# A change to a kernel

A Trainium2 kernel in raw Bass. Each change is traced through the code before it is run; then its result is given, and at the end why.

## The inputs

From the reference program:

~~~python
D_MODEL = 1024
BATCH = 1
SEQ = 1024
DEPTH = 1
PLE_DIM = 256
D_POOL = D_MODEL // 2
POOL_WINDOWS = (2, 4, 8, 16)
N_POOL_GROUPS = len(POOL_WINDOWS)
POOL_GROUP_DIM = D_POOL // N_POOL_GROUPS
SB_HEADS = 8
SB_HEAD_DIM = 64
D_SB = SB_HEADS * SB_HEAD_DIM
Q_BLOCK = 128
D_FF = ((8 * D_MODEL // 3 + 255) // 256) * 256
D_IN = D_POOL + 3 * D_SB + 2 * D_MODEL
RMS_EPS = 1e-6
A_HEADS = 8
A_HEAD_DIM = 64
A_WIDTH = A_HEADS * A_HEAD_DIM
DECAY_LORA = 64
ICLR_LORA = 64
DECAY_SCALE = 0.6065306597
GN_EPS = 64e-5
B_HEADS = 8
QK_NOPE_DIM = 64
QK_ROPE_DIM = 32
V_HEAD_DIM = 64
Q_LORA_RANK = 256
KV_LORA_RANK = 128
B_WIDTH = B_HEADS * V_HEAD_DIM
ROPE_THETA = 10000.0
NORM_EPS = 1e-6
N_BRANCHES = 2
SHIFT_COLS = 3 * A_WIDTH + DECAY_LORA + ICLR_LORA
IN_COLS = SHIFT_COLS + A_WIDTH + Q_LORA_RANK + KV_LORA_RANK + QK_ROPE_DIM + B_WIDTH + N_BRANCHES * D_MODEL
_drawn_inputs = setup_inputs
def setup_inputs(seed=0):
    out = dict(first_inputs(seed))
    for name, value in second_inputs(seed + 1).items():
        if name != "x":
            out[name + "_2"] = value
    return out
def setup_inputs(seed=0):
    import zlib
    import numpy as np
    out = dict(_drawn_inputs(seed))
    spreads = {}
    factors = {'pool_scale': 3.754,
     'norm_ple': 8.0,
     'b_gate_2': 8.0,
     'k_k_2': 48.2,
     'gn_bias_2': 57.728,
     'g_q_2': 8.0,
     'g_kv_2': 7.702,
     'w0_2': 3.371,
     'w_decay_up_2': 6.325,
     'w_iclr_up_2': 2.88,
     'k_a_2': 8.0,
     'gn_gain_2': 8.0}
    for name, (base, spread) in spreads.items():
        noise = np.random.default_rng([zlib.crc32(name.encode()), seed]).standard_normal(out[name].shape)
        drawn = base * np.exp(spread * noise) if base else spread * noise
        out[name] = __import__('jax').numpy.asarray(drawn.astype(out[name].dtype))
    for name, factor in factors.items():
        out[name] = (out[name] * factor).astype(out[name].dtype)
    return out
~~~

## The kernel

This version passes the check below. Parts that the changes do not touch are left out, as marked.

~~~python
from contextlib import ExitStack
import numpy as np
import concourse.bass as bass
from concourse import mybir
F32 = mybir.dt.float32
F32R = mybir.dt.float32r
I32 = mybir.dt.int32
ACT = mybir.ActivationFunctionType
ALU = mybir.AluOpType
AX = mybir.AxisListType
P = 128
D = 1024
S = 1024
# ... lines 14 to 20 stand in the diff
PAIRS = 4
HD = 64
FF = 2816
FF_TILES = FF // P
FF_CHUNKS = (8, 8, 6)
assert sum(FF_CHUNKS) == FF_TILES
GN_EPS = 64e-5
DECAY = 0.6065306597
CH = 64
NC = HALF // CH
LEVELS = 5
ROPE = 32
ROPE_THETA = 10000.0
MLA_SCALE = (HD + ROPE) ** -0.5
ROUND = 1.5 * 2.0 ** 23
TWO_PI = (6.28125, 1.93500518798828125e-3, 3.0199159819e-07)
PI_BELOW = 3.1415925
CONST = {}
_at = 0
for _name, _width in (("ident", P), ("mean", P), ("headsum", P),
                      ("sb_mask", P), ("mla_mask", P), ("pair_ident", HD), ("strict_t", HD), ("strict", HD),
                      ("incl_t", HD), ("lev0", HD), ("lev0_t", HD), ("lev1", HD), ("lev2", HD), ("lev3", HD),
                      ("lev4", HD), ("lev5", HD), ("rope_sum", P), ("pool_count", 64), ("reset", HALF),
                      ("rope", 8)):
    CONST[_name] = (_at, _at + _width)
    _at += _width
N_CONST = _at
VEC = {}
_at = 0
for _name, _width in (("norm_mix", 8), ("norm_ffn", 8), ("norm_ple", 8), ("norm_final", 8), ("pool_scale", 4),
                      ("g_pre", 8), ("g_post", 8), ("b_gate", 16), ("mu", 13), ("w0", 4), ("a0", 4), ("k_k", 4),
                      ("k_a", 4), ("r_k", 4), ("gn_gain", 4), ("gn_bias", 4), ("g_q", 2), ("g_kv", 1)):
    VEC[_name] = _at
    _at += _width
N_VEC = _at
BLK = {"pool": 0}
TILE = {"pool": 0}
def _stage(name, after, blocks, tiles):
    BLK[name] = BLK[after] + blocks
    TILE[name] = TILE[after] + tiles
_stage("sb", "pool", 4, 4)
_stage("merge", "sb", 16, 16)
_stage("out", "merge", 24, 32)
_stage("ffn", "out", 8, 8)
_stage("ple", "ffn", 2 * FF_TILES + KT * len(FF_CHUNKS), 2 * FF_TILES + KT * len(FF_CHUNKS))
_stage("mla", "ple", 16, 16)
_stage("rwkv", "mla", 4 + 2 * 4, 4 + 5 * 4)
_stage("merge2", "rwkv", 2 + 4 * 8, 2 + 10 * 4)
_stage("out2", "merge2", 8, 16)
_stage("end", "out2", 8, 8)
class Core:
    def __init__(self, nc, ctx):
        self.nc, self.ctx, self.sems = nc, ctx, {}
        self.ahead, self.half = {}, {}
    def sem(self, name):
        if name not in self.sems:
            self.sems[name] = self.ctx.enter_context(self.nc.semaphore(name))
        return self.sems[name]
    def at(self, name, offset, shape, dt=F32):
        return self.nc.alloc_sbuf_tensor_at(name, [P, *shape], dt, offset=offset)
def layout(nc, ctx):
    k = Core(nc, ctx)
    kb = 1024
    W = 16512
    K = W + 24 * kb
    H = K + 10 * kb
# ... lines 87 to 92 left out
    k.const = k.at("const", K, [N_CONST])
    k.vec = k.at("vec", V + 12 * kb, [N_VEC])
    k.one = k.at("one", V + 12 * kb + 4 * N_VEC, [1])
    k.h_hi = k.at("h_hi", H, [KT, S], F32R)
    k.h_lo = k.at("h_lo", H + 32 * kb, [KT, S], F32R)
    k.x = k.at("x_res", X, [KT, S])
    k.inv = k.at("inv", V, [S])
    k.tmp0 = k.at("tmp0", V + 4 * kb, [S])
    k.tmp1 = k.at("tmp1", V + 8 * kb, [S])
    k.tmp = [k.tmp0, k.tmp1]
    k.sq = [k.tmp0, k.tmp1]
    k.sq_ple = [k.at(f"sq_ple{n}", C + (24 + 4 * n) * kb, [S]) for n in range(2)]
    k.sumsq = k.at("sumsq", C + 56 * kb, [S])
    k.std = k.at("std", C + 60 * kb, [S])
    k.u_pad = k.at("u_pad", X, [16 + S])
    k.win = [k.at(f"win{n}", X + (n + 1) * 4160, [16 + S]) for n in range(2)]
    k.pooled = k.at("pooled", X + 3 * 4160, [S])
    k.ya_hi = k.at("ya_hi", C, [4, S], F32R)
    k.ya_lo = k.at("ya_lo", C + 16 * kb, [4, S], F32R)
    k.yb_hi = k.at("yb_hi", C + 32 * kb, [4, S], F32R)
    k.yb_lo = k.at("yb_lo", C + 48 * kb, [4, S], F32R)
    k.sb_q = [k.at(f"sb_q{h}", X + 4 * h * kb, [S]) for h in range(2)]
    k.sb_k = k.at("sb_k", X + 8 * kb, [S])
    k.sb_v = k.at("sb_v", X + 12 * kb, [KT, P])
    k.sb_a = k.at("sb_a", X + 16 * kb, [2, S])
    k.sb_f = k.at("sb_f", X + 24 * kb, [2, S])
    k.sb_vt = k.at("sb_vt", V + 4 * kb, [S])
    k.sb_o = k.at("sb_o", V + 4 * kb, [KT, P])
    k.sb_at = k.at("sb_at", V + 8 * kb, [2, HALF])
    k.merged = k.at("merged", X, [KT, S])
    k.x_again = k.at("x_again", C, [KT, S])
    k.hid_hi = k.at("hid_hi", C, [SUB, S], F32R)
    k.hid_lo = k.at("hid_lo", C + 32 * kb, [SUB, S], F32R)
    k.p_raw = k.at("p_raw", C + 16 * kb, [2, S])
    k.p_hi = k.at("p_hi", C, [2, S], F32R)
    k.p_lo = k.at("p_lo", C + 8 * kb, [2, S], F32R)
    k.cq_hi = k.at("cq_hi", X, [2, S], F32R)
    k.cq_lo = k.at("cq_lo", X + 8 * kb, [2, S], F32R)
    k.ckv_hi = k.at("ckv_hi", X + 16 * kb, [1, S], F32R)
    k.ckv_lo = k.at("ckv_lo", X + 20 * kb, [1, S], F32R)
    k.trig = k.at("trig", X + 24 * kb, [S])
    k.inv_q = k.at("inv_q", X + 28 * kb, [S])
    k.inv_kv = k.at("inv_kv", C, [S])
    k.mla_k = k.at("mla_k", C + 4 * kb, [S])
    k.mla_q = k.at("mla_q", C + 8 * kb, [S])
    k.mla_v = k.at("mla_v", C + 12 * kb, [2, KT, HD])
    k.mla_p = k.at("mla_p", C + 16 * kb, [2, S])
    k.mla_o = k.at("mla_o", C + 24 * kb, [KT, P])
    k.mla_gate = k.at("mla_gate", C + 28 * kb, [S])
    k.mla_vt = k.at("mla_vt", V + 4 * kb, [S])
    k.mla_out = k.at("mla_out", C + 32 * kb, [4, S])
    k.mla_pt = k.at("mla_pt", V + 8 * kb, [2, HALF])
    k.latent = k.at("latent", C + 32 * kb, [3, S])
    k.latent_sq = k.at("latent_sq", C + 44 * kb, [3, S])
    k.latent_std = k.at("latent_std", C + 56 * kb, [2, S])
    k.pos = k.at("pos", V + 4 * kb, [S], I32)
    k.angle = k.at("angle", V + 8 * kb, [S])
    k.turns = k.at("turns", X + 16 * kb, [S])
    k.pe_raw = k.at("pe_raw", X + 20 * kb, [S])
# ... lines 152 to 157 stand in the diff
    at = X + 3 * 4128
    k.rw_z = k.at("rw_z", at, [S])
    k.rw_sg = k.at("rw_sg", at + 4 * kb, [S])
    k.rw_b = k.at("rw_b", at + 8 * kb, [S])
    k.rw_kk = k.at("rw_kk", at + 12 * kb, [S])
    k.rw_centred = k.at("rw_centred", at + 16 * kb, [HALF])
    k.rw_s = k.at("rw_s", at + 18 * kb, [HD])
    k.rw_pc = k.at("rw_pc", at + 18 * kb + 256, [S // CH])
    assert at + 18 * kb + 320 <= C
    k.rw_up = k.at("rw_up", K + 4 * N_CONST + 32, [P])
    k.rw_d = k.at("rw_d", V + 4 * kb, [S])
    k.rw_e = k.at("rw_e", V + 8 * kb, [S])
    k.rw_t = [k.at(f"rw_t{n}", V + (4 + 2 * n) * kb, [HALF]) for n in range(3)]
    k.gate_out = k.at("gate_out", V + 4 * kb, [S])
    k.rw_rstd = k.at("rw_rstd", V + 10 * kb, [HALF])
    k.rw_l = k.at("rw_l", C, [S])
    k.rw_wdad = k.at("rw_wdad", C + 4 * kb, [S])
    k.rw_out = k.at("rw_out", C + 8 * kb, [2, HALF])
    at = C + 12 * kb
    for name in ("rp", "kkp", "bq", "kq", "be", "ke", "rkv"):
        k.ahead[name] = [k.at(f"rw_{name}{g}", at + 2 * g * kb, [NC, HD]) for g in range(2)]
        at += 4 * kb
    for name in ("lt", "akt", "xm", "xt", "t1", "arbt", "arkt", "kkp_tm", "v_tm", "be_tm", "ke_tm", "akv"):
        k.half[name] = k.at(f"rw_{name}", at, [NC, HD])
        at += 2 * kb
    assert at <= V
    for name, room in (("w1_t", "lt"), ("u0", "xm"), ("u", "t1"), ("s", "akt"), ("y", "akv")):
        k.half[name] = k.half[room]
    k.back = [k.at(f"back{n}", at, [S]) for n, at in enumerate([X + 4 * n * kb for n in (0, 1, 2, 5, 6)] + [C, C + 4 * kb])]
    k.yb2_hi, k.yb2_lo, k.ya2_hi, k.ya2_lo = (k.at(name, H + 16 * n * kb, [PAIRS, S], F32R)
                                              for n, name in enumerate(("yb2_hi", "yb2_lo", "ya2_hi", "ya2_lo")))
    k.x1_again = k.at("x1_again", C, [KT, S])
    k.dps = nc.alloc_psum_tensor("dps", [P, 2, S], F32)
    k.aps = nc.alloc_psum_tensor("aps", [P, 4, HALF], F32)
    return k
def const(k, name, lo=0, hi=P):
    a, b = CONST[name]
    return k.const[lo:hi, a:b]
def vec(k, name, n):
    return k.vec[:, bass.ds(n + VEC[name], 1)] if not isinstance(n, int) else k.vec[:, VEC[name] + n:VEC[name] + n + 1]
def one(t, n):
    return t[:, n, :] if isinstance(n, int) else t[:, bass.ds(n, 1), :].rearrange("p a t -> p (a t)")
def dense(k, pe, blk, slot, sub, rhs_hi, rhs_lo, n_k, pair, use, done, rows=P, ready=None,
          first=True, last=True):
    pe.wait_ge(k.sem("w_split"), blk + 1)
    if first:
        pe.wait_ge(k.sem(f"pair{pair}_out"), use + 1)
    for t in range(n_k):
        if ready is not None:
            pe.wait_ge(k.sem(ready[0]), ready[1] + t + 1)
        for n, (w, x) in enumerate(((k.w_hi, rhs_hi), (k.w_hi, rhs_lo), (k.w_lo, rhs_hi))):
            for h in range(2):
                mm = k.nc.tensor.matmul(k.dps[0:rows, pair, h * HALF:(h + 1) * HALF], w[:, slot, sub + t, 0:rows],
                                        x(t)[:, h * HALF:(h + 1) * HALF],
                                        start=first and t == 0 and n == 0, stop=last and t == n_k - 1 and n == 2)
    if done is not None:
        mm.then_inc(k.sem(done), 1)
def dense_part(k, pe, blk, slot, pair, use, done, lo, hi):
    if lo == 0:
        pe.wait_ge(k.sem("w_split"), blk + 1)
        pe.wait_ge(k.sem(f"pair{pair}_out"), use + 1)
    for n in range(lo, hi):
        t, h = n // 6, n % 2
        w, x = ((k.w_hi, k.h_hi), (k.w_hi, k.h_lo), (k.w_lo, k.h_hi))[n % 6 // 2]
        mm = k.nc.tensor.matmul(k.dps[:, pair, h * HALF:(h + 1) * HALF], w[:, slot, t, :], x[:, t, h * HALF:(h + 1) * HALF],
                                start=n < 2, stop=n >= 6 * KT - 2, skip_group_check=True)
    if hi == 6 * KT:
        mm.then_inc(k.sem(done), 1)
def stat(k, pe, norm):
    pe.wait_ge(k.sem("sumsq_done"), KT * (norm + 1) + 2)
    for h in range(2):
        mm = k.nc.tensor.matmul(k.aps[:, h, :], const(k, "mean"), k.sumsq[:, h * HALF:(h + 1) * HALF],
                                start=True, stop=True)
    mm.then_inc(k.sem("stat_done"), 1)
def fixed_wait(k, act):
    act.wait_ge(k.sem("vec_loaded"), 16)
def split_act(k, act, n, gain=None, src=None):
    src = k.x if src is None else src
    scale = 1.0 if gain is None else vec(k, gain, n)
    if not isinstance(n, int):
        fixed_wait(k, act)
    k.nc.scalar.activation(one(k.h_hi, n), one(src, n), ACT.Copy, scale=scale).then_inc(k.sem("h_hi_done"), 1)
def split_dve(k, dve, fill, n, gain=None, src=None):
    src = k.x if src is None else src
    dve.wait_ge(k.sem("h_hi_done"), n + (KT * fill + 1))
    if gain is None:
        ins = k.nc.vector.tensor_tensor(one(k.h_lo, n), one(src, n), one(k.h_hi, n).bitcast(F32), ALU.subtract)
    else:
        ins = k.nc.vector.scalar_tensor_tensor(one(k.h_lo, n), one(src, n), vec(k, gain, n),
                                               one(k.h_hi, n).bitcast(F32), ALU.mult, ALU.subtract)
    ins.then_inc(k.sem("h_lo_done"), 1)
def square_wait(k, act, norm, n):
    act.wait_ge(k.sem("sumsq_done"), n + (KT * norm + 1))
def square_act(k, act, norm, n, sq, waited=False):
    if not waited:
        square_wait(k, act, norm, n)
    if not isinstance(n, int) and not waited:
        fixed_wait(k, act)
    k.nc.scalar.activation(sq, one(k.x, n), ACT.Square).then_inc(k.sem("sq_done"), 1)
def sumsq_begin(k, dve, norm):
    if norm:
        dve.wait_ge(k.sem("stat_done"), norm)
    k.nc.vector.memset(k.sumsq[:, :], 0.0).then_inc(k.sem("sumsq_zero"), 1)
    dve.wait_ge(k.sem("sumsq_zero"), norm + 1)
def sumsq_dve(k, dve, norm, n, sq):
    dve.wait_ge(k.sem("sumsq_done"), n + (KT * norm + 2))
    dve.wait_ge(k.sem("sq_done"), n + (KT * norm + 1))
    k.nc.vector.tensor_tensor(k.sumsq[:, :], k.sumsq[:, :], sq, ALU.add).then_inc(k.sem("sumsq_done"), 1)
def inv_act(k, act, norm):
    act.wait_ge(k.sem("stat_done"), norm + 1)
    k.nc.scalar.activation(k.std[:, :], k.aps[:, 0:2, :].rearrange("p a b -> p (a b)"), ACT.Sqrt,
                           bias=EPS).then_inc(k.sem("std_done"), 1)
def inv_dve(k, dve, norm):
    dve.wait_ge(k.sem("std_done"), norm + 1)
    k.nc.vector.reciprocal(k.inv[:, :], k.std[:, :]).then_inc(k.sem("inv_done"), 1)
    dve.wait_ge(k.sem("inv_done"), norm + 1)
def rows(x):
    return lambda t: x[:, t, :]
def entry_act(k, act, x_t):
    for q in range(4):
        act.dma_start(k.x[:, 2 * q:2 * q + 2, :], x_t[:, 2 * q:2 * q + 2, :]).then_inc(k.sem(f"x_loaded{q}"), 16)
    act.wait_ge(k.sem("vec_loaded"), 16)
    for n in range(KT):
        if n % 2 == 0:
            act.wait_ge(k.sem(f"x_loaded{n // 2}"), 16)
# ... lines 283 to 288 stand in the diff
    for n in range(KT):
        split_dve(k, dve, 0, n, "norm_mix")
        sumsq_dve(k, dve, 0, n, k.sq[n % 2][:, :])
    inv_dve(k, dve, 0)
def pool_pe(k, pe):
    for g in range(POOL_GROUPS):
        dense(k, pe, BLK["pool"] + g, g % 2, 0, rows(k.h_hi), rows(k.h_lo), KT, g % 2, g // 2, "blk_done",
              ready=("h_lo_done", 0) if g == 0 else None)
        if g == 0:
            pe.wait_ge(k.sem("const_loaded"), 16)
            stat(k, pe, 0)
def pool_dve(k, dve):
    v = k.nc.vector
    dve.wait_ge(k.sem("const_loaded"), 16)
    v.memset(k.u_pad[:, 0:16], 0.0).then_inc(k.sem("u_zero"), 1)
    sums = 0
    for g, w in enumerate(WINDOWS):
        dve.wait_ge(k.sem("blk_done"), BLK["pool"] + g + 1)
        if g == 0:
            dve.wait_ge(k.sem("inv_done"), 1)
            dve.wait_ge(k.sem("u_zero"), 1)
        v.tensor_tensor(k.u_pad[:, 16:], k.dps[:, g % 2, :], k.inv[:, :], ALU.mult).then_inc(k.sem(f"pair{g % 2}_out"), 1)
        dve.wait_ge(k.sem(f"pair{g % 2}_out"), g // 2 + 2)
        src, reach, step = k.u_pad, 1, 1
        while step < w:
            dst = k.win[0] if src is not k.win[0] else k.win[1]
            v.tensor_tensor(dst[:, reach:], src[:, reach:], src[:, reach - step:16 + S - step],
                            ALU.add).then_inc(k.sem("win_done"), 1)
            sums += 1
            dve.wait_ge(k.sem("win_done"), sums)
            src, step = dst, 2 * step
            reach += step
        if g:
            dve.wait_ge(k.sem("pool_hi_done"), g)
        a = CONST["pool_count"][0] + 16 * g
        v.tensor_tensor(k.pooled[:, 0:16], src[:, 16:32], k.const[:, a:a + 16], ALU.mult).then_inc(k.sem("head_done"), 1)
        v.scalar_tensor_tensor(k.pooled[:, 16:], src[:, 32:], 1.0 / w, k.u_pad[:, 32:], ALU.mult,
                               ALU.subtract).then_inc(k.sem("body_done"), 1)
        dve.wait_ge(k.sem("head_done"), g + 1)
        v.tensor_tensor(k.pooled[:, 0:16], k.pooled[:, 0:16], k.u_pad[:, 16:32], ALU.subtract).then_inc(k.sem("pooled_done"), 1)
        dve.wait_ge(k.sem("pool_hi_done"), g + 1)
        v.tensor_tensor(k.ya_lo[:, g, :], k.pooled[:, :], k.ya_hi[:, g, :].bitcast(F32),
                        ALU.subtract).then_inc(k.sem("pool_lo_done"), 1)
def pool_act(k, act):
    for g in range(POOL_GROUPS):
        act.wait_ge(k.sem("body_done"), g + 1)
        act.wait_ge(k.sem("pooled_done"), g + 1)
        k.nc.scalar.activation(k.ya_hi[:, g, :], k.pooled[:, :], ACT.Copy).then_inc(k.sem("pool_hi_done"), 1)
UNITS = [(0, b) for b in range(KT)] + [(1, b) for b in range(KT - 1, -1, -1)]
N_UNITS = len(UNITS)
TURNS = [(u, first, min(4, b + 1 - first)) for u, (h, b) in enumerate(UNITS) for first in range(0, b + 1, 4)]
N_TURNS = len(TURNS)
UNIT_END = [max(g for g, t in enumerate(TURNS) if t[0] == u) for u in range(N_UNITS)]
HEAD_END = [max(g for g, t in enumerate(TURNS) if UNITS[t[0]][0] == h) for h in range(2)]
def unit_turns(u):
    return [g for g, t in enumerate(TURNS) if t[0] == u]
def sb_z(k, u):
    return k.aps[:, 2 * (u % 2):2 * (u % 2) + 2, :].rearrange("p a b -> p (a b)")
def sb_turned(k, g):
    return k.dps[:, 1 - g % 2, 0:HALF]
def sb_sums(k, h):
    return k.dps[:, 1 - h, HALF:]
# ... lines 351 to 356 stand in the diff
        dense(k, pe, blk + 1, 1, 0, rows(k.h_hi), rows(k.h_lo), KT, 1, use, "blk_done")
        dense(k, pe, blk + 2, 0, 0, rows(k.h_hi), rows(k.h_lo), KT, 0, use + 1, "blk_done")
        def scores(u):
            h, b = UNITS[u]
            if u >= 2:
                pe.wait_ge(k.sem("sb_beta_done"), i * N_UNITS + (u - 1))
            for lo in range(0, (b + 1) * P, HALF):
# ... lines 364 to 370 stand in the diff
            pe.wait_ge(k.sem("sb_a_done"), i * N_UNITS + (u + 1))
            if g >= 2:
                pe.wait_ge(k.sem("sb_at_done"), i * N_TURNS + (g - 1))
            for t in range(n):
                mm = k.nc.tensor.transpose(sb_turned(k, g)[:, t * P:(t + 1) * P], k.sb_a[:, u % 2, (first + t) * P:(first + t + 1) * P], ident)
            mm.then_inc(k.sem("sb_t_done"), 1)
        def values(g):
            u, first, n = TURNS[g]
            h, b = UNITS[u]
            pe.wait_ge(k.sem("sb_at_done"), i * N_TURNS + (g + 1))
            for t in range(n):
                mm = mul(sb_sums(k, h)[:, b * HD:(b + 1) * HD], k.sb_at[:, g % 2, t * P:(t + 1) * P],
                         k.sb_v[:, first + t, h * HD:(h + 1) * HD], start=g in (0, HEAD_END[0] + 1) and t == 0,
                         stop=first + t == b, skip_group_check=True)
            mm.then_inc(k.sem("sb_pv_done"), 1)
        pe.wait_ge(k.sem("pair0_out"), use + 2)
        pe.wait_ge(k.sem("pair1_out"), use + 2)
        pe.wait_ge(k.sem("sb_y_done"), i + 1)
        scores(0)
        pe.wait_ge(k.sem("pair0_out"), use + 3)
        for b in range(KT):
            mm = k.nc.tensor.transpose(k.aps[:, 2 + b // 4, (b % 4) * P:(b % 4 + 1) * P], k.sb_vt[:, b * P:(b + 1) * P], ident)
        mm.then_inc(k.sem("sb_vtr_done"), 1)
        pe.wait_ge(k.sem("sb_v_done"), i + 1)
        scores(1)
        for s in range(2, N_UNITS + 2):
            if s < N_UNITS:
                scores(s)
            for g in unit_turns(s - 2):
                turn(g)
                if g:
                    values(g - 1)
        values(N_TURNS - 1)
        pe.wait_ge(k.sem("pool_lo_done"), POOL_GROUPS)
        pe.wait_ge(k.sem("sb_o_done"), i * 2 + 1)
        dense(k, pe, blk + 3, 1, 0, lambda t: one(k.ya_hi, i), lambda t: one(k.ya_lo, i), 1, 1, use + 1, "blk_done")
        pe.wait_ge(k.sem("sb_o_done"), i * 2 + 2)
        for b in range(KT):
            mm = k.nc.tensor.transpose(k.aps[:, b // 4, b % 4 * P:(b % 4 + 1) * P], k.sb_o[:, b, :], ident)
        mm.then_inc(k.sem("sb_ot_done"), 1)
def sb_dve(k, dve):
    v = k.nc.vector
    v.memset(k.zero[:, :], 0.0)
    v.memset(k.sb_q[0][HD:P, :], 0.0)
    v.memset(k.sb_q[1][0:HD, :], 0.0).then_inc(k.sem("sb_pad_done"), 1)
    dve.wait_ge(k.sem("sb_pad_done"), 1)
    dve.sem_inc(k.sem("sb_y_done"), 1)
    with dve.Fori(0, PAIRS) as i:
        blk, use = i * 4 + BLK["sb"], i * 2 + TILE["sb"] // 2
        dve.wait_ge(k.sem("blk_done"), blk + 1)
        for h, head in enumerate(HEADS):
            ins = v.scalar_tensor_tensor(k.sb_q[h][head, :], k.dps[head, 0, :], HD ** -0.5, k.inv[head, :], ALU.mult, ALU.mult)
        ins.then_inc(k.sem("pair0_out"), 1)
        dve.wait_ge(k.sem("blk_done"), blk + 2)
        v.tensor_tensor(k.sb_k[:, :], k.dps[:, 1, :], k.inv[:, :], ALU.mult).then_inc(k.sem("pair1_out"), 1)
        dve.wait_ge(k.sem("blk_done"), blk + 3)
        v.tensor_tensor(k.sb_vt[:, :], k.dps[:, 0, :], k.inv[:, :], ALU.mult).then_inc(k.sem("pair0_out"), 1)
        for u in range(N_UNITS):
            w = (UNITS[u][1] + 1) * P
# ... lines 430 to 441 left out
        v.tensor_tensor(one(k.yb_lo, i), k.aps[:, 0:2, :].rearrange("p a b -> p (a b)"), one(k.yb_hi, i).bitcast(F32),
                        ALU.subtract).then_inc(k.sem("sb_y_done"), 1)
def sb_act(k, act):
    a = k.nc.scalar
    def copy(i, g):
# ... lines 447 to 450 left out
        a.activation(k.sb_at[:, g % 2, 0:n * P], sb_turned(k, g)[:, 0:n * P], ACT.Copy).then_inc(k.sem("sb_at_done"), 1)
    def take(i, h):
        act.wait_ge(k.sem("sb_pv_done"), i * N_TURNS + (HEAD_END[h] + 1))
        a.activation(k.sb_o[:, :, h * HD:(h + 1) * HD], sb_sums(k, h).rearrange("p (a b) -> p a b", a=KT), ACT.Copy).then_inc(k.sem("sb_o_done"), 1)
    with act.Fori(0, PAIRS) as i:
        act.wait_ge(k.sem("sb_vtr_done"), i + 1)
        for s in range(N_UNITS + 2):
            if s < N_UNITS:
                z, w = sb_z(k, s), (UNITS[s][1] + 1) * P
# ... lines 460 to 463 left out
            if s == 0:
                a.activation(k.sb_v[:, :, :].rearrange("p a b -> p (a b)"), k.aps[:, 2:4, :].rearrange("p a b -> p (a b)"),
                             ACT.Copy).then_inc(k.sem("sb_v_done"), 1)
# ... lines 467 to 478 left out
        a.activation(one(k.ya_hi, i), k.dps[:, 1, :], ACT.Copy, scale=vec(k, "pool_scale", i)).then_inc(k.sem("sb_ya_hi_done"), 1)
        act.wait_ge(k.sem("sb_ot_done"), i + 1)
        fixed_wait(k, act)
        a.activation(one(k.yb_hi, i), k.aps[:, 0:2, :].rearrange("p a b -> p (a b)"), ACT.Copy).then_inc(k.sem("sb_yb_hi_done"), 1)
# ... lines 483 to 569 left out
    before, blk, tile = 0, BLK["ffn"], TILE["ffn"]
    for c, n in enumerate(FF_CHUNKS):
        yield c, n, before, blk, tile, blk + 2 * n, tile + 2 * n
        before, blk, tile = before + n, blk + 2 * n + KT, tile + 2 * n + KT
def ffn_pe(k, pe):
    for c, n_f, before, blk, tile, blk_d, tile_d in ffn_places():
# ... lines 576 to 586 left out
    for c, n_f, before, blk, tile, blk_d, tile_d in ffn_places():
# ... lines 588 to 610 left out
def ffn_act(k, act):
    a = k.nc.scalar
    for c, n_f, before, blk, tile, blk_d, tile_d in ffn_places():
        with act.Fori(0, n_f) as i:
# ... lines 615 to 618 left out
            a.activation(one(k.hid_hi, i), k.tmp1[:, :], ACT.Copy).then_inc(k.sem("hid_hi_done"), 1)
# ... lines 620 to 654 left out
def ple_act(k, act, p_t):
# ... lines 656 to 659 left out
    for t in range(2):
        a.activation(k.p_hi[:, t, :], k.p_raw[:, t, :], ACT.Copy).then_inc(k.sem("p_hi_done"), 1)
# ... lines 662 to 690 left out
def latent_pe(k, pe):
    b = BLK["mla"]
    mul = k.nc.tensor.matmul
# ... lines 694 to 699 left out
    for h in range(2):
        mm = mul(k.aps[:, h, :], const(k, "rope_sum", HD, P), k.pe_raw[HD:P, h * HALF:(h + 1) * HALF], start=True, stop=True)
    mm.then_inc(k.sem("pe_sum_done"), 1)
    pe.wait_ge(k.sem("latent_sq_done"), 1)
    for h in range(2):
        mm = mul(k.aps[:, 2 + h, :], const(k, "mean"), k.latent_sq[:, 2, h * HALF:(h + 1) * HALF], start=True, stop=True)
# ... lines 706 to 708 left out
    for h in range(2):
        for n in range(2):
            mm = mul(k.aps[:, h, :], const(k, "mean"), k.latent_sq[:, n, h * HALF:(h + 1) * HALF], start=n == 0, stop=n == 1)
    mm.then_inc(k.sem("latent_stat_done"), 1)
def latent_dve(k, dve):
    v = k.nc.vector
    r = CONST["rope"][0]
    col = lambda n: k.const[:, r + n:r + n + 1]
# ... lines 717 to 741 left out
    v.reciprocal(k.inv_kv[:, :], k.latent_std[:, 0, :]).then_inc(k.sem("latent_inv_done"), 1)
    dve.wait_ge(k.sem("latent_hi_done"), 1)
    v.scalar_tensor_tensor(k.ckv_lo[:, 0, :], k.latent[:, 2, :], vec(k, "g_kv", 0), k.ckv_hi[:, 0, :].bitcast(F32),
                           ALU.mult, ALU.subtract).then_inc(k.sem("latent_lo_done"), 1)
    for n in range(2):
        dve.wait_ge(k.sem("latent_hi_done"), n + 2)
        v.scalar_tensor_tensor(k.cq_lo[:, n, :], k.latent[:, n, :], vec(k, "g_q", n), k.cq_hi[:, n, :].bitcast(F32),
                               ALU.mult, ALU.subtract).then_inc(k.sem("latent_lo_done"), 1)
    dve.wait_ge(k.sem("latent_std_done"), 2)
    v.reciprocal(k.inv_q[:, :], k.latent_std[:, 1, :]).then_inc(k.sem("latent_inv_done"), 1)
    dve.wait_ge(k.sem("latent_inv_done"), 2)
def latent_act(k, act):
    a = k.nc.scalar
    act.wait_ge(k.sem("angle_done"), 8)
    a.activation(k.trig[:, :], k.angle[:, :], ACT.Sin).then_inc(k.sem("sin_done"), 1)
    act.wait_ge(k.sem("pair1_out"), LATENT_USE + 2)
    a.activation(k.latent_sq[:, 2, :], k.latent[:, 2, :], ACT.Square).then_inc(k.sem("latent_sq_done"), 1)
    act.wait_ge(k.sem("pe_sum_done"), 1)
    a.activation(k.mla_k[HD:P, :], k.aps[HD:P, 0:2, :].rearrange("p a b -> p (a b)"), ACT.Copy).then_inc(k.sem("pe_key_done"), 1)
    a.activation(k.ckv_hi[:, 0, :], k.latent[:, 2, :], ACT.Copy, scale=vec(k, "g_kv", 0)).then_inc(k.sem("latent_hi_done"), 1)
    for n in range(2):
        act.wait_ge(k.sem(f"pair{n}_out"), LATENT_USE + 3)
        a.activation(k.latent_sq[:, n, :], k.latent[:, n, :], ACT.Square).then_inc(k.sem("latent_sq_done"), 1)
        a.activation(k.cq_hi[:, n, :], k.latent[:, n, :], ACT.Copy, scale=vec(k, "g_q", n)).then_inc(k.sem("latent_hi_done"), 1)
    for n, (bank, width) in enumerate(((2, 128), (0, 256))):
        act.wait_ge(k.sem("latent_stat_done"), n + 1)
        a.activation(k.latent_std[:, n, :], k.aps[:, bank:bank + 2, :].rearrange("p a b -> p (a b)"), ACT.Sqrt, bias=EPS,
                     scale=D / width).then_inc(k.sem("latent_std_done"), 1)
MLA_USE0 = LATENT_USE + 2
MLA_USES = 5
MLA_USE1 = LATENT_USE + 2
GROUPS = [(b, g, min(4, b + 1 - g)) for b in range(KT) for g in range(0, b + 1, 4)]
N_GROUPS = len(GROUPS)
def mla_pe(k, pe):
    mla_queries_pe(k, pe, 0, 0)
    mla_keys_pe(k, pe, 0, 0)
    with pe.Fori(0, PAIRS - 1) as i:
        mla_pair_pe(k, pe, i, False)
    mla_pair_pe(k, pe, PAIRS - 1, True)
def mla_block(i):
    return i * 2 + (BLK["mla"] + 4)
def mla_use(i, h):
    return i * MLA_USES + (MLA_USE0 + 2 * h)
def mla_queries_pe(k, pe, i, h):
    if h == 0:
        pe.wait_ge(k.sem("latent_lo_done"), 3)
    dense(k, pe, mla_block(i), 0, 3 * h, rows(k.cq_hi), rows(k.cq_lo), 2, 0, mla_use(i, h), "mla_proj_done")
def mla_keys_pe(k, pe, i, h):
    dense(k, pe, mla_block(i), 0, 3 * h + 2, rows(k.ckv_hi), rows(k.ckv_lo), 1, 0, mla_use(i, h) + 1, "blk_done" if h else "mla_proj_done")
def mla_pair_pe(k, pe, i, end):
    mul, ident = k.nc.tensor.matmul, const(k, "ident")
    for h in range(2):
        def scores(b):
            n = i * 16 + (8 * h + b + 1)
            r = b % 2
            if b >= 2:
                pe.wait_ge(k.sem("mla_exp_done"), n - 2)
            for lo in range(0, (b + 1) * P, HALF):
                hi = min(lo + HALF, (b + 1) * P)
# ... lines 801 to 807 stand in the diff
            c = i * 2 * N_GROUPS + (N_GROUPS * h + g)
            pe.wait_ge(k.sem("mla_exp_done"), i * 16 + (8 * h + b + 1))
            if g:
                pe.wait_ge(k.sem("mla_pt_done"), c)
            for t in range(n):
                mm = k.nc.tensor.transpose(k.dps[:, 1, t * P:(t + 1) * P], k.mla_p[:, b % 2, (first + t) * P:(first + t + 1) * P], ident)
            mm.then_inc(k.sem("mla_t_done"), 1)
        def values(g):
            b, first, n = GROUPS[g]
            pe.wait_ge(k.sem("mla_pt_done"), i * 2 * N_GROUPS + (N_GROUPS * h + g + 1))
            for t in range(n):
                mm = mul(k.dps[:, 1, HALF + b * HD:HALF + (b + 1) * HD], k.mla_pt[:, g % 2, t * P:(t + 1) * P],
                         k.mla_v[:, h, first + t, :], start=g == 0 and t == 0, stop=first + t == b, skip_group_check=True)
            mm.then_inc(k.sem("mla_pv_done"), 1)
        def ahead(step):
            if h == 0:
                step(k, pe, i, 1)
# ... lines 825 to 836 stand in the diff
        pe.wait_ge(k.sem("mla_v_done"), i * 2 + (h + 1))
        if h:
            pe.wait_ge(k.sem("mla_o_done"), i * 2 + 1)
        g = 0
        for s in range(2, KT + 2):
            if s < KT:
                scores(s)
            elif s == KT:
                ahead(mla_queries_pe)
            else:
                ahead(mla_keys_pe)
            while g < N_GROUPS and GROUPS[g][0] == s - 2:
                turn(g)
                if g:
                    values(g - 1)
                g += 1
        values(N_GROUPS - 1)
        if h == 0:
            dense(k, pe, mla_block(i) + 1, 1, 0, rows(k.h_hi), rows(k.h_lo), KT, 0, i * MLA_USES + (MLA_USE0 + 4), "blk_done")
    pe.wait_ge(k.sem("mla_o_done"), i * 2 + 2)
    for b in range(KT):
        mm = k.nc.tensor.transpose(k.aps[:, 2 + b // 4, b % 4 * P:(b % 4 + 1) * P], k.mla_o[:, b, :], ident)
    mm.then_inc(k.sem("mla_yt_done"), 1)
def mla_dve(k, dve):
    dve.sem_inc(k.sem("mla_out_done"), 1)
    mla_proj_dve(k, dve, 0, 0)
    with dve.Fori(0, PAIRS - 1) as i:
        mla_pair_dve(k, dve, i, False)
    mla_pair_dve(k, dve, PAIRS - 1, True)
def mla_proj_dve(k, dve, i, h):
    v = k.nc.vector
    use = mla_use(i, h)
    dve.wait_ge(k.sem("mla_proj_done"), i * 3 + (2 * h + 1))
    v.tensor_tensor(k.mla_q[:, :], k.dps[:, 0, :], k.inv_q[:, :], ALU.mult).then_inc(k.sem("pair0_out"), 1)
    dve.wait_ge(k.sem("pair0_out"), use + 2)
    v.tensor_tensor(k.mla_q[HD:P, :], k.mla_q[HD:P, :], k.trig[HD:P, :], ALU.mult).then_inc(k.sem("mla_q_done"), 1)
    if h:
        dve.wait_ge(k.sem("blk_done"), mla_block(i) + 1)
    else:
        dve.wait_ge(k.sem("mla_proj_done"), i * 3 + 2)
    v.tensor_tensor(k.mla_k[0:HD, :], k.dps[0:HD, 0, :], k.inv_kv[0:HD, :], ALU.mult).then_inc(k.sem("mla_k_done"), 1)
    v.tensor_tensor(k.mla_vt[HD:P, :], k.dps[HD:P, 0, :], k.inv_kv[HD:P, :], ALU.mult).then_inc(k.sem("pair0_out"), 1)
def mla_pair_dve(k, dve, i, end):
    v = k.nc.vector
    for h in range(2):
        for b in range(KT):
            n = i * 16 + (8 * h + b + 1)
            r = b % 2
            dve.wait_ge(k.sem("mla_s_done"), n)
            v.tensor_reduce(k.mla_max[:, r, 0:1], k.aps[:, 2 * r:2 * r + 2, :].rearrange("p a b -> p (a b)")[:, 0:(b + 1) * P],
                            AX.X, ALU.max).then_inc(k.sem("mla_max_done"), 1)
            dve.wait_ge(k.sem("mla_max_done"), n)
            v.tensor_scalar(k.mla_max[:, r, 1:2], k.mla_max[:, r, 0:1], -MLA_SCALE, None, ALU.mult).then_inc(k.sem("mla_neg_done"), 1)
        if h == 0:
            mla_proj_dve(k, dve, i, 1)
        elif not end:
            mla_proj_dve(k, dve, i + 1, 0)
        dve.wait_ge(k.sem("mla_exp_done"), i * 16 + 8 * (h + 1))
        v.reciprocal(k.mla_sum[:, 1, h, :], k.mla_sum[:, 0, h, :]).then_inc(k.sem("mla_rsum_done"), 1)
        dve.wait_ge(k.sem("mla_rsum_done"), i * 2 + (h + 1))
        dve.wait_ge(k.sem("mla_pv_done"), i * 2 * N_GROUPS + N_GROUPS * (h + 1))
        v.tensor_tensor(k.mla_o[:, :, h * HD:(h + 1) * HD], k.dps[:, 1, HALF:2 * HALF].rearrange("p (a b) -> p a b", a=KT),
# ... lines 899 to 904 left out
    v.tensor_tensor(one(k.mla_out, i), k.aps[:, 2:4, :].rearrange("p a b -> p (a b)"), k.mla_gate[:, :], ALU.mult).then_inc(k.sem("mla_out_done"), 1)
    dve.wait_ge(k.sem("mla_out_done"), i + 2)
def mla_act(k, act):
    a = k.nc.scalar
    with act.Fori(0, PAIRS) as i:
        for h in range(2):
            act.wait_ge(k.sem("mla_vtr_done"), i * 2 + (h + 1))
            a.activation(k.mla_v[:, h, :, :].rearrange("p a b -> p (a b)"), k.dps[:, 1, 0:HALF], ACT.Copy).then_inc(k.sem("mla_v_done"), 1)
            g = 0
            for s in range(KT + 2):
                while g < N_GROUPS and GROUPS[g][0] == s - 2:
# ... lines 916 to 920 left out
                    a.activation(k.mla_pt[:, g % 2, 0:w], k.dps[:, 1, 0:w], ACT.Copy).then_inc(k.sem("mla_pt_done"), 1)
                    g += 1
                if s < KT:
# ... lines 924 to 926 left out
                    a.activation(k.mla_p[:, r, 0:(s + 1) * P], k.aps[:, 2 * r:2 * r + 2, :].rearrange("p a b -> p (a b)")[:, 0:(s + 1) * P],
# ... lines 928 to 934 left out
        self.sem, self.names = sem, names
# ... lines 936 to 959 left out
class Half:
    def __init__(self, k, i, g):
        self.k, self.i, self.g = k, i, g
        self.tokens = slice(g * HALF, (g + 1) * HALF)
    def at(self, steps, name):
        n = len(steps.names)
        return self.i * (2 * n) + (self.g * n + steps.names.index(name) + 1)
    def wait(self, engine, steps, name):
        engine.wait_ge(self.k.sem(steps.sem), self.at(steps, name))
def bank(k, name):
    return k.aps[:, PRODUCTS.names.index(name) % BANKS, :]
# ... lines 971 to 975 left out
def masked(k, name):
    return const(k, name).rearrange("p (a b) -> p a b", a=1).to_broadcast([P, NC, HD])
def both(k, out, lhs, rhs, start=True, stop=True):
    for head in HEADS:
        mm = k.nc.tensor.matmul(out[head], lhs[head], rhs[head], start=start, stop=stop, skip_group_check=True)
    return mm
def rw_pe(k, pe):
    mul = k.nc.tensor.matmul
# ... lines 984 to 995 left out
def rw_pair_pe(k, pe, i, before):
    mul = k.nc.tensor.matmul
    blk, use0, use1 = rw_block(i), i * RW_USES + (RW_USE0 + 1), i * RW_USES + RW_USE1
    pe.wait_ge(k.sem("rw_up_loaded"), i * 16 + 16)
    for n, (use, done) in enumerate(((use0, "rw_w_done"), (use1, "rw_a_done"))):
        pe.wait_ge(k.sem(f"pair{n}_out"), use + 2)
        for h in range(2):
            mm = mul(k.dps[:, n, h * HALF:(h + 1) * HALF], k.rw_up[HEADS[n], :], k.rw_wdad[HEADS[n], h * HALF:(h + 1) * HALF],
# ... lines 1004 to 1006 left out
    for h in range(2):
        mm = mul(k.aps[:, h, :], const(k, "headsum"), k.rw_e[:, h * HALF:(h + 1) * HALF], start=True, stop=True)
# ... lines 1009 to 1016 left out
def rw_half_pe(k, pe, u, before, tiles):
# ... lines 1018 to 1023 left out
        for at in range(filled, min(filled + n, 6 * KT * len(tiles))):
# ... lines 1025 to 1027 left out
    def free(name):
# ... lines 1029 to 1034 left out
    def turned(name, lhs):
        ident = const(k, "pair_ident")
        fill(1)
        for c in range(NC):
            mm = both(k, bank(k, name)[:, c * CH:(c + 1) * CH], lhs[:, c, :], ident)
        mm.then_inc(product, 1)
    u.wait(pe, AHEAD, "rk")
    k.nc.tensor.matmul(bank(k, "rk"), const(k, "headsum"), flat(made["rkv"]), start=True, stop=True).then_inc(product, 1)
# ... lines 1043 to 1048 left out
    free("ak_t")
    each_chunk("ak_t", made["kq"], made["kkp"])
    free("rb_t")
    each_chunk("rb_t", made["bq"], made["rp"])
    free("rk_t")
    each_chunk("rk_t", made["kq"], made["rp"])
    free("kkp_tm")
    turned("kkp_tm", made["kkp"])
    free("v_tm")
    fill(1)
    for c in range(NC):
        t = slice(u.g * HALF + c * CH, u.g * HALF + (c + 1) * CH)
        mm = both(k, bank(k, "v_tm")[:, c * CH:(c + 1) * CH], k.rw_v[:, t], const(k, "pair_ident"))
# ... lines 1062 to 1064 left out
    free("akv")
    u.wait(pe, COPIES, "v_tm")
    each_chunk("akv", m["akt"], m["v_tm"])
    free("be_tm")
    turned("be_tm", made["be"])
    free("ke_tm")
    turned("ke_tm", made["ke"])
    for l in LEVEL_STEPS:
        free(f"t{l}")
# ... lines 1074 to 1077 left out
        if l < LEVELS:
            free(f"x{l}")
            each_chunk(f"x{l}", m["xt"], m["t1"], FILL_LEVEL)
        free(f"xt{l}")
        each_chunk(f"xt{l}", m["t1"], m["xt"], FILL_LEVEL)
    free("u0")
# ... lines 1084 to 1086 left out
    free("w1_t")
# ... lines 1088 to 1091 left out
    for c in range(NC):
        at = slice(c % 2 * HD, (c % 2 + 1) * HD)
        u.wait(pe, VALUES, f"s{c - 1}" if c else "s_in")
        fill(FILL_S)
        both(k, k.aps[:, 0, at], m["w1_t"][:, c, :], m["s"][:, c, :]).then_inc(product, 1)
        both(k, k.aps[:, 1, at], m["ke_tm"][:, c, :], m["v_tm"][:, c, :], stop=False)
        u.wait(pe, VALUES, f"u{c}")
        fill(FILL_U)
        both(k, k.aps[:, 1, at], m["be_tm"][:, c, :], m["u"][:, c, :], start=False).then_inc(product, 1)
    if before is not None:
        before.wait(pe, Y_COPIES, "std")
    for c in range(NC):
        t = slice(c * CH, (c + 1) * CH)
        fill(FILL_Y)
        both(k, k.aps[:, 3, t], m["s"][:, c, :], made["rp"][:, c, :], stop=False)
        both(k, k.aps[:, 3, t], m["v_tm"][:, c, :], m["arkt"][:, c, :], start=False, stop=False)
        mm = both(k, k.aps[:, 3, t], m["u"][:, c, :], m["arbt"][:, c, :], start=False)
    mm.then_inc(k.sem("rw_y_product"), 1)
    fill(6 * KT * len(tiles))
def rw_result_pe(k, pe, u, name):
    src, wait = {"mean": (flat(k.half["y"]), (Y_COPIES, "y")), "var": (k.rw_out[:, u.g, :], (Y_COPIES, "sq"))}[name]
    u.wait(pe, *wait)
    k.nc.tensor.matmul(k.aps[:, 3, :], const(k, "headsum"), src, start=True, stop=True).then_inc(k.sem("rw_y_product"), 1)
# ... lines 1115 to 1140 left out
def rw_pair_dve(k, dve, i, before):
# ... lines 1142 to 1157 left out
    for h in range(2):
        t = slice(h * HALF, (h + 1) * HALF)
        v.tensor_tensor_scan(k.rw_l[:, t], const(k, "reset"), k.rw_sg[:, t], 0.0, ALU.mult, ALU.add).then_inc(k.sem("rw_l_done"), 1)
# ... lines 1161 to 1187 left out
def rw_ahead_dve(k, dve, u, steps):
# ... lines 1189 to 1193 left out
    mul = lambda name, x, y: v.tensor_tensor(out[name], x, y, ALU.mult)
    for n in steps:
        name = AHEAD.names[n]
        if name == "rp":
            u.wait(dve, EXPS, "p")
            ins = mul("rp", k.rw_r[:, ts], p[:, :])
        elif name == "kkp":
            u.wait(dve, EXPS, "pp")
            ins = mul("kkp", k.rw_kk[:, ts], pp[:, :])
        elif name == "bq":
            u.wait(dve, EXPS, "q")
            ins = mul("bq", k.rw_b[:, ts], q[:, :])
        elif name == "kq":
            ins = mul("kq", k.rw_k[:, ts], q[:, :])
# ... lines 1208 to 1210 left out
        elif name == "be":
            u.wait(dve, EXPS, "e")
            ins = mul("be", k.rw_b[:, ts], p[:, :])
        elif name == "ke":
            ins = mul("ke", k.rw_k[:, ts], p[:, :])
# ... lines 1216 to 1258 left out
def rw_chunks_dve(k, dve, u):
# ... lines 1260 to 1265 left out
    for c in range(NC):
        at = slice(c % 2 * HD, (c % 2 + 1) * HD)
        u.wait(dve, PRODUCTS, f"w1s{c}")
        v.scalar_tensor_tensor(m["u"][:, c, :], k.aps[:, 0, at], -1.0, m["u0"][:, c, :], ALU.mult, ALU.subtract).then_inc(made, 1)
# ... lines 1270 to 1274 left out
        v.scalar_tensor_tensor(out, m["s"][:, c, :], pc, k.aps[:, 1, at], ALU.mult, ALU.add).then_inc(made, 1)
def rw_result_dve(k, dve, u, step):
# ... lines 1277 to 1279 left out
    if step == "centred":
        u.wait(dve, Y_PRODUCTS, "mean")
        v.scalar_tensor_tensor(y[:, :], k.aps[:, 3, :], -1.0 / HD, flat(k.half["y"]), ALU.mult, ALU.add).then_inc(made, 1)
# ... lines 1283 to 1300 left out
def rw_act(k, act, w_up, branches, gates):
# ... lines 1302 to 1314 left out
    a.activation(k.ya2_hi[:, PAIRS - 1, :], k.rw_out[:, :, :].rearrange("p a b -> p (a b)"), ACT.Copy).then_inc(k.sem("branch_hi_done"), 1)
    gate_load(k, act, 0, 1, gates)
def rw_pair_act(k, act, i, before, w_up, branches, gates):
# ... lines 1318 to 1330 left out
    a.activation(k.rw_d[:, :], k.aps[:, 0:2, :].rearrange("p a b -> p (a b)"), ACT.Sqrt).then_inc(k.sem("rw_kk_root_done"), 1)
# ... lines 1332 to 1350 left out
def rw_gate_act(k, act, u, n, gates):
# ... lines 1352 to 1359 left out
    k.nc.scalar.activation(k.gate_out[:, :], k.dps[:, pair, :], ACT.Copy).then_inc(k.sem(f"pair{pair}_out"), 1)
# ... lines 1361 to 1364 left out
def rw_half_act(k, act, u, before, after, branches, gates):
# ... lines 1366 to 1368 left out
    def copy(name):
        u.wait(act, PRODUCTS, name)
        a.activation(flat(m[name]), bank(k, name), ACT.Copy).then_inc(k.sem("rw_copy"), 1)
# ... lines 1372 to 1401 left out
def rw_result_act(k, act, u, step):
    a = k.nc.scalar
    done = k.sem("rw_y_copy")
    if step == "y":
        u.wait(act, Y_PRODUCTS, "y")
        a.activation(flat(k.half["y"]), k.aps[:, 3, :], ACT.Copy).then_inc(done, 1)
# ... lines 1408 to 1411 left out
    else:
        u.wait(act, Y_PRODUCTS, "var")
        a.activation(k.rw_rstd[:, :], k.aps[:, 3, :], ACT.Sqrt, bias=GN_EPS, scale=1.0 / HD).then_inc(done, 1)
# ... lines 1415 to 1429 left out
def back_act(k, act):
    act.wait_ge(k.sem("blk_done"), BLK["merge2"])
    for n in range(BACK):
        act.wait_ge(k.sem(f"branch_loaded{n}"), 16)
        k.nc.scalar.activation(back_tile(k, n)[0], k.back[n][:, :], ACT.Copy).then_inc(k.sem("branch_hi_done"), 1)
# ... lines 1435 to 1529 left out
def stream_sync(k, sp, w_stream, n_blk, consts):
    for s in range(2):
        sp.dma_start(k.w_raw[:, s], w_stream[s]).then_inc(k.sem(f"w_loaded{s}"), 16)
    sp.dma_start(k.const[:, :], consts).then_inc(k.sem("const_loaded"), 16)
# ... lines 1534 to 1559 left out
def program(nc, ctx, t, n_blk, out):
# ... lines 1561 to 1563 left out
    def _(sp):
        sp.dma_start(k.vec[:, :], t["vec"]).then_inc(k.sem("vec_loaded"), 16)
        stream_sync(k, sp, t["w_stream"], n_blk, t["const"])
# ... lines 1567 to 1620 left out
def constants():
    c = np.zeros((P, N_CONST), np.float32)
# ... lines 1623 to 1625 left out
    put("ident", p == q)
    put("mean", 1.0 / D)
    put("headsum", p // HD == q // HD)
    put("sb_mask", np.where(q >= p, NEG, 0.0))
    put("mla_mask", np.where(q > p, NEG, 0.0))
# ... lines 1631 to 1642 left out
    put("reset", (np.arange(HALF) % CH != 0)[None, :])
# ... lines 1644 to 1658 left out
        b, at = np.zeros((P, SUB, P), np.float32), 0
# ... lines 1660 to 1729 left out
def kernel(**inputs):
# ... lines 1731 to 1733 left out
    arrays = {"x_t": np.ascontiguousarray(tiles(i["x"][0].T)), "p_t": np.ascontiguousarray(tiles(i["p"][0, 0].T)),
              "w_stream": stream(i), "vec": vectors(i), "const": constants(),
# ... lines 1736 to 1747 left out
~~~

## The check

Each version is built for the chip and then run in the instruction-level simulator with its race detector on. The run must end, and the outputs must be finite and agree with the reference within bounds. A version can fail by a data race, a semaphore race, a deadlock, NaN or inf, wrong values, a read of memory that it has not written, or a refusal by the build. The simulator fills memory that was never written with NaN and refuses most reads of bytes that still belong to an earlier tile.

## Change 1, to the kernel above

~~~diff
--- before.py
+++ after.py
@@ -14,7 +14,7 @@
 HALF = 512
 KT = D // P
 SUB = 8
-NEG = -1.0e30
+NEG = -2.0 ** 100
 EPS = 1e-6
 POOL_GROUPS = 4
 WINDOWS = (2, 4, 8, 16)
@@ -152,6 +152,9 @@
     free = V + 12 * kb + 4 * N_VEC + 32
     k.mla_max = k.at("mla_max", free, [2, 2])
     k.mla_sum = k.at("mla_sum", free + 32, [2, 2, KT])
+    k.ident_r = k.at("ident_r", free + 192, [P], F32R)
+    k.sb_mask_r = k.at("sb_mask_r", free + 192 + 512, [P], F32R)
+    k.mla_mask_r = k.at("mla_mask_r", K + 4 * N_CONST + 32 + 512, [P], F32R)
     k.zero = k.at("zero", free + 160, [1])
     k.rw_pad = [k.at(f"rw_{name}", X + 4128 * n, [S + 1]) for n, name in enumerate("rkv")]
     k.rw_r, k.rw_k, k.rw_v = (t[:, 1:S + 1] for t in k.rw_pad)
@@ -283,6 +286,9 @@
         split_act(k, act, n, "norm_mix")
         square_act(k, act, 0, n, k.sq[n % 2][:, :])
     inv_act(k, act, 0)
+    act.wait_ge(k.sem("const_loaded"), 16)
+    for out, name in ((k.ident_r, "ident"), (k.sb_mask_r, "sb_mask"), (k.mla_mask_r, "mla_mask")):
+        k.nc.scalar.activation(out[:, :], const(k, name), ACT.Copy).then_inc(k.sem("masks_done"), 1)
 def entry_dve(k, dve):
     dve.wait_ge(k.sem("vec_loaded"), 16)
     sumsq_begin(k, dve, 0)
@@ -351,6 +357,7 @@
 def sb_pe(k, pe):
     mul, ident = k.nc.tensor.matmul, const(k, "ident")
     pe.wait_ge(k.sem("sb_pad_done"), 1)
+    pe.wait_ge(k.sem("masks_done"), 3)
     with pe.Fori(0, PAIRS) as i:
         blk, use = i * 4 + BLK["sb"], i * 2 + TILE["sb"] // 2
         dense(k, pe, blk, 0, 0, rows(k.h_hi), rows(k.h_lo), KT, 0, use, "blk_done")
@@ -364,7 +371,7 @@
                 hi = min(lo + HALF, (b + 1) * P)
                 mm = mul(sb_z(k, u)[:, lo:hi], k.sb_q[h][:, b * P:(b + 1) * P], k.sb_k[:, lo:hi],
                          start=True, stop=False, skip_group_check=True)
-            mm = mul(sb_z(k, u)[:, b * P:(b + 1) * P], ident, const(k, "sb_mask"), start=False, stop=True, skip_group_check=True)
+            mm = mul(sb_z(k, u)[:, b * P:(b + 1) * P], k.ident_r[:, :], k.sb_mask_r[:, :], start=False, stop=True, skip_group_check=True)
             mm.then_inc(k.sem("sb_z_done"), 1)
         def turn(g):
             u, first, n = TURNS[g]
@@ -801,7 +808,7 @@
                 mm = mul(k.aps[:, 2 * r + lo // HALF, 0:hi - lo], k.mla_q[:, b * P:(b + 1) * P], k.mla_k[:, lo:hi],
                          start=True, stop=False, skip_group_check=True)
             at = b * P % HALF
-            mm = mul(k.aps[:, 2 * r + b * P // HALF, at:at + P], ident, const(k, "mla_mask"), start=False, stop=True, skip_group_check=True)
+            mm = mul(k.aps[:, 2 * r + b * P // HALF, at:at + P], k.ident_r[:, :], k.mla_mask_r[:, :], start=False, stop=True, skip_group_check=True)
             mm.then_inc(k.sem("mla_s_done"), 1)
         def turn(g):
             b, first, n = GROUPS[g]
@@ -825,12 +832,11 @@
             elif not end:
                 step(k, pe, i + 1, 0)
         pe.wait_ge(k.sem("pair0_out"), mla_use(i, h) + 3)
-        for b in range(KT):
-            mm = mul(k.dps[:, 1, b * HD:(b + 1) * HD], k.mla_vt[HD:P, b * P:(b + 1) * P], const(k, "ident", HD, P)[:, HD:P],
-                     start=True, stop=True)
-        mm.then_inc(k.sem("mla_vtr_done"), 1)
         pe.wait_ge(k.sem("mla_q_done"), i * 2 + (h + 1))
         scores(0)
+        for b in range(KT):
+            mm = k.nc.tensor.transpose(k.dps[:, 1, b * HD:(b + 1) * HD], k.mla_vt[HD:P, b * P:(b + 1) * P], const(k, "ident", HD, P)[:, HD:P])
+        mm.then_inc(k.sem("mla_vtr_done"), 1)
         if h == 0:
             pe.wait_ge(k.sem("mla_out_done"), i + 1)
         scores(1)
~~~

### Trace

1. Hunks in order.
- `NEG` goes from -1e30 to -2^100; it fills `sb_mask` and `mla_mask`.
- `layout` adds three [P] F32R tiles of 512 bytes per partition: `ident_r` at `free + 192`, `sb_mask_r` at `free + 704`, `mla_mask_r` at `K + 4 * N_CONST + 544`.
- `entry_act` gains a wait on `const_loaded` and three Copy activations, each incrementing the new `masks_done`.
- `sb_pe` gains `wait_ge(masks_done, 3)`.
- The SB mask matmul takes the F32R operands.
- The MLA mask matmul likewise.
- `mla_pair_pe`: eight value matmuls into `dps[:, 1, 0:512]` become transposes and move behind `scores(0)`.

2. NEG. -2^100 is about -1.27e30, the size of the old value. A power of two has no mantissa bits to lose in F32R, and the products with the identity are 1 × -2^100 or 0 × -2^100 = 0. Could it overflow? A sum of 1024 masked entries stays near 1.3e33, inside fp32. A masked logit still absorbs any ordinary score. The SB arithmetic after the mask is left out, but its input changes by only a factor of 1.27.

3. Space in K. N_CONST: five 128s make 640; eleven HD entries make 704; rope_sum, pool_count, reset and rope make 128 + 64 + 512 + 8 = 712. The total is 2056, or 8224 bytes. `rw_up` lies at K+8256 to K+8768. `mla_mask_r` lies at K+8768 to K+9280. `H = K + 10 * kb` is K+10240, so the new tile is adjacent to `rw_up` without overlap and below `h_hi`.

4. Space at the end. N_VEC: 32 + 4 + 16 + 16 + 13 + 28 + 3 = 112, or 448 bytes, so `free` = V+12288+480. `mla_max` takes free to free+16, `mla_sum` free+32 to free+160, `zero` free+160 to free+164. `ident_r` is free+192 to free+704 and `sb_mask_r` free+704 to free+1216. Nothing printed overlaps.
The top is V+12288+1696. X, C and V are defined in left-out lines. The printed extents suggest H + 64 KiB, X + 32 KiB and C + 64 KiB (`assert at <= V` ends at C + 64 KiB exactly). With W=16512: K=41088, H=51328, X=116864, C=149632, V=215168, top 229152. The Trainium skill's SBUF page gives 224 KiB active, 229376 bytes, with 16 KiB of scratch, which the base of 16512 already steps over. That leaves 224 bytes, on those inferred bases. A third tile would not fit there, consistent with `mla_mask_r` going to K.

5. New activations. Each reads `const(k, name)`, [128,128] fp32 in SBUF, and writes F32R, the same form as the `h_hi` copies. Is `const` loaded? `act.wait_ge(k.sem("const_loaded"), 16)` directly precedes them, and one DMA adds the 16. Could the wait block? `inv_act` has already waited on `stat_done`, which PE raises only after its own `const_loaded` wait, so no new cycle arises.

6. `masks_done`. Three increments on ACT reach exactly 3, and nothing printed clears it. PE waits for 3 at the head of `sb_pe`, after `pool_pe`. ACT reaches the copies before `pool_act`, and they need only `const`. Reads in the MLA stage come later on the PE queue, behind the same wait, and nothing printed rewrites the three tiles. That covers writer before reader for each new name.

7. SB mask matmul. In `scores(u)` the fp32 matmuls use `start=True` over `lo:hi`, then the mask uses `start=False` on `b*P:(b+1)*P`. For b=0 it is columns 0:128 in the first bank; b=3 gives 384:512, still that bank; b=7 gives 896:1024, where lo=512 has just set the bits. So every masked column is accumulated onto. Both mask operands are F32R, so there is no mixed pair inside one instruction; the fp32 accumulator receives either type. K, M and N are all 128.

8. MLA mask matmul. b=7: bank `2*r + 1`, `at = 384`, after the score chunk at lo=512 with width 512. b=4: bank `2*r+1`, `at=0`, chunk width 128. Each lies within what `start=True` just wrote. `ident` is still used by `turn` and the final transposes, so the name stays live.

9. Transpose shapes. Input `mla_vt[HD:P, b*P:(b+1)*P]` is 64 partitions by 128; the identity `[HD:P, HD:P]` is 64 by 64 on the same partitions; the output is [128, 64]. That matches `in.T @ identity`. All are fp32, as with the existing `sb_vt` transposes, and the row group starts at 64, a legal tile position. Does a partial-height identity break it? The replaced matmul used identical slices, and the diagonal of that sub-block is ones. The PSUM page's two-slot write warning concerns 1- and 2-byte elements, not fp32. Each b takes columns b*64, so eight fill bank 512 wide; a later clearing of bits leaves earlier data in place.

10. Moved order. The removed block had no wait of its own; `pair0_out >= mla_use + 3` still precedes it, which covers the `mla_vt` write. It now also stands behind `mla_q_done`. DVE issues that increment in `mla_proj_dve` before the `mla_vt` write, so no extra dependence forms.
Does `scores(0)` need ACT, which sits on `mla_vtr_done`? `if b >= 2` guards the `mla_exp_done` wait, so b=0 does not. PE therefore reaches the transposes, ACT copies `mla_v`, and only then exponentiates b=0. `scores(2)` waits for n-2, after the `mla_v_done` wait. No cycle for h=0, h=1, or the last pair.

11. PSUM reuse. The transposes overwrite the first bank of dps pair 1. The previous half's last `mla_pt` copy is covered by `values(N_GROUPS - 1)` waiting on `mla_pt_done`, earlier on PE. DVE's `mla_o` read uses `HALF:2*HALF`, the other bank. `scores(0)` writes aps banks 0 and 1, whose last exponentials precede those values; the `mla_out` reader is on banks 2 and 3, still guarded by `mla_out_done` before `scores(1)`.

12. `mla_vt` overwrite. The next `mla_vt` write waits for a projection that PE issues later, in `ahead(mla_keys_pe)`. Matmuls complete in program order, so the later transposes finish first. `mla_q` and `mla_k` have the same guard.

13. Weighing. No fault is found. The riskiest new access is the 64-row transpose moved behind `scores(0)`; the `b >= 2` guard excludes a cycle and `pair0_out` orders its input. Remaining doubt is the 224-byte margin on inferred bases and builder rules on partial transposes. The forecast is a pass.

Verdict before the run: it passes the check (chance of passing: 82 in 100).

### Result

The version passed the check. It also gave the right result on a Trainium2 chip.

## Why change 1 passed

A near version read memory that it had not written, or went out of bounds:

~~~text
RuntimeError: Attempt to read data for sbuf tensor ident_r_114 (id: 71) accessed memory that's potentially conflicting with
  - zero_117 (line 80, 
~~~

From that version to this one:

~~~diff
--- before.py
+++ after.py
@@ -153,6 +153,6 @@
     k.mla_max = k.at("mla_max", free, [2, 2])
     k.mla_sum = k.at("mla_sum", free + 32, [2, 2, KT])
-    k.ident_r = k.at("ident_r", free + 160, [P], F32R)
-    k.sb_mask_r = k.at("sb_mask_r", free + 160 + 512, [P], F32R)
+    k.ident_r = k.at("ident_r", free + 192, [P], F32R)
+    k.sb_mask_r = k.at("sb_mask_r", free + 192 + 512, [P], F32R)
     k.mla_mask_r = k.at("mla_mask_r", K + 4 * N_CONST + 32 + 512, [P], F32R)
     k.zero = k.at("zero", free + 160, [1])
~~~

The easiest place to break is the byte layout after `free`. `k.zero` stands at `free + 160`, although its line comes below the new ones, and takes 4 bytes up to `free + 164`. `mla_sum` ends at `free + 160`. The passing line `k.ident_r = k.at("ident_r", free + 192, [P], F32R)` starts 28 bytes beyond `zero`. `sb_mask_r` follows at `free + 704`, where `ident_r` ends, and runs to `free + 1216`.

The near version put `ident_r` at `free + 160`, so its first 4 bytes, column 0 on every partition, were also `zero`. The message names that pair: a read of `ident_r` conflicting with `zero`. In `sb_dve`, `v.memset(k.zero[:, :], 0.0)` writes those bytes, and the mask matmuls read them. Offsets given to `alloc_sbuf_tensor_at` are fixed by hand; the check refuses most reads of bytes that another tensor wrote last, as its message shows for `ident_r` and `zero`. On a chip the zeroed column would likely drop the mask of row 0 of each block; not run.

The other new pieces also hold. `masks_done` orders the copies before the matmuls, and the moved transposes keep their `pair0_out` wait, with no exponential wait in `scores(0)`.

The trace in hindsight. The forecast was right. Step 4 decided it: it placed `zero` at free+160 to free+164 and `ident_r` at free+192 to free+704, the distance the near version lacked. Step 10 closed the moved transposes by the `b >= 2` guard.

One detail in step 11 is false: it has `scores(0)` write aps banks 0 and 1, but with b=0 the loop over `lo` runs once and writes only columns 0:128 of bank 0. The ordering argued there covers that smaller write, so its conclusion stands. The 224-byte margin recounts, from 229376 - 229152, but rests on inferred X, C and V bases. Step 2's SB arithmetic, and the place in step 6 of the copies before `pool_act`, rest on left-out lines. The pass settles the doubts of step 13: the build accepted the space and the partial-height transposes. The chip run, reported separately, gave the right result.

To carry over. When a change adds tensors at hand-computed SBUF offsets, compare their byte ranges with every tensor placed from the same base, including small ones declared on later lines.
